# A change to a kernel

A Trainium2 kernel in Tile. Each change is traced through the code before it is run; then its result is given, and at the end why.

## The inputs

From the reference program:

~~~python
D_MODEL = 2048
BATCH = 1
SEQ = 256
DEPTH = 1
SSM_WIDTH = D_MODEL // 2
SSM_GROUP = 16
SSM_GROUPS = SSM_WIDTH // SSM_GROUP
SSM_STATE = 64
DT_MIN = 0.001
DT_MAX = 0.1
ATTN_HEADS = 8
HEAD_DIM = 128
ATTN_WIDTH = ATTN_HEADS * HEAD_DIM
MOBA_BLOCK = 256
MOBA_TOPK = 3
Q_BLOCK = 128
REL_BUCKETS = 32
REL_MAX_DIST = 128
D_FF = 4 * D_MODEL
N_MOD = 6
EPS = 1e-6
NEG_INF = -1e30
IN_WIDTH = SSM_WIDTH + 3 * ATTN_WIDTH + 2 * D_MODEL
kernel_name = "hybrid_s5_moba_gated_block"
_drawn_inputs = setup_inputs
def setup_inputs(seed: int = 0) -> dict:
    key = jax.random.key(seed)
    ks = jax.random.split(key, 24)
    f32 = jnp.float32
    nrm = lambda k, shape, s: jax.random.normal(k, shape, f32) * s
    n_idx = jnp.arange(SSM_STATE, dtype=f32)
    a_re = -0.5 + nrm(ks[4], (DEPTH, SSM_GROUPS, SSM_STATE), 0.01)
    a_im = math.pi * n_idx + nrm(ks[5], (DEPTH, SSM_GROUPS, SSM_STATE), 0.01)
    log_dt = jax.random.uniform(ks[6], (DEPTH, SSM_GROUPS), f32,
                                math.log(DT_MIN), math.log(DT_MAX))
    return {
        "x": nrm(ks[0], (BATCH, SEQ, D_MODEL), 1.0),
        "c": nrm(ks[1], (BATCH, D_MODEL), 1.0),
        "rel_bias": nrm(ks[2], (REL_BUCKETS, ATTN_HEADS), 0.5),
        "w_ada": nrm(ks[3], (DEPTH, D_MODEL, N_MOD * D_MODEL), 0.5 * D_MODEL ** -0.5),
        "b_ada": nrm(ks[7], (DEPTH, N_MOD * D_MODEL), 0.02),
        "norm_mix_g": 1.0 + nrm(ks[8], (DEPTH, D_MODEL), 0.02),
        "w_in": nrm(ks[9], (DEPTH, D_MODEL, IN_WIDTH), D_MODEL ** -0.5),
        "ssm_a_re": a_re,
        "ssm_a_im": a_im,
        "ssm_log_dt": log_dt,
        "ssm_b_re": nrm(ks[10], (DEPTH, SSM_GROUPS, SSM_STATE, SSM_GROUP), (2 * SSM_GROUP) ** -0.5),
        "ssm_b_im": nrm(ks[11], (DEPTH, SSM_GROUPS, SSM_STATE, SSM_GROUP), (2 * SSM_GROUP) ** -0.5),
        "ssm_c_re": nrm(ks[12], (DEPTH, SSM_GROUPS, SSM_GROUP, SSM_STATE), (2 * SSM_STATE) ** -0.5),
        "ssm_c_im": nrm(ks[13], (DEPTH, SSM_GROUPS, SSM_GROUP, SSM_STATE), (2 * SSM_STATE) ** -0.5),
        "ssm_d": nrm(ks[14], (DEPTH, SSM_WIDTH), 1.0),
        "w_glu": nrm(ks[15], (DEPTH, SSM_WIDTH, SSM_WIDTH), SSM_WIDTH ** -0.5),
        "b_glu": nrm(ks[16], (DEPTH, SSM_WIDTH), 0.02),
        "w_proj_ssm": nrm(ks[17], (DEPTH, SSM_WIDTH, D_MODEL), SSM_WIDTH ** -0.5),
        "w_proj_attn": nrm(ks[18], (DEPTH, ATTN_WIDTH, D_MODEL), ATTN_WIDTH ** -0.5),
        "w_out": nrm(ks[19], (DEPTH, D_MODEL, D_MODEL), D_MODEL ** -0.5),
        "norm_mlp_g": 1.0 + nrm(ks[20], (DEPTH, D_MODEL), 0.02),
        "w_ff1": nrm(ks[21], (DEPTH, D_MODEL, D_FF), D_MODEL ** -0.5),
        "w_ff2": nrm(ks[22], (DEPTH, D_FF, D_MODEL), D_FF ** -0.5),
        "norm_final_g": 1.0 + nrm(ks[23], (D_MODEL,), 0.02),
    }
def setup_inputs(seed=0):
    import zlib
    import numpy as np
    out = dict(_drawn_inputs(seed))
    spreads = {}
    factors = {'rel_bias': 3.412,
     'norm_mix_g': 8.0,
     'ssm_a_re': 64.0,
     'ssm_a_im': 64.0,
     'ssm_log_dt': 64.0,
     'ssm_b_re': 64.0,
     'ssm_b_im': 64.0,
     'ssm_c_re': 64.0,
     'ssm_c_im': 64.0,
     'w_glu': 2.732,
     'b_glu': 64.0,
     'norm_mlp_g': 6.184,
     'norm_final_g': 8.323}
    for name, (base, spread) in spreads.items():
        noise = np.random.default_rng([zlib.crc32(name.encode()), seed]).standard_normal(out[name].shape)
        drawn = base * np.exp(spread * noise) if base else spread * noise
        out[name] = __import__('jax').numpy.asarray(drawn.astype(out[name].dtype))
    for name, factor in factors.items():
        out[name] = (out[name] * factor).astype(out[name].dtype)
    return out
~~~

## The kernel

This version passes the check below. Parts that the changes do not touch are left out, as marked.

~~~python
import math
from contextlib import ExitStack, nullcontext
import numpy as np
import concourse.bacc as bacc
import concourse.bass as bass
import concourse.tile as tile
from concourse import mybir
from concourse.bass_utils import run_bass_kernel_spmd as _run
from concourse.masks import make_identity
F32 = mybir.dt.float32
F32R = mybir.dt.float32r
I32 = mybir.dt.int32
AF = mybir.ActivationFunctionType
OP = mybir.AluOpType
AX = mybir.AxisListType
P = 128
S = 256
D = 2048
KT = D // P
DFF = 8192
H = 8
EPS = 1e-6
NEG = -1e30
MAGIC = 12582912.0
LOG2E = 1.4426950408889634
LN2H = 0.693145751953125
LN2L = math.log(2.0) - LN2H
INV2PI = 1.0 / (2.0 * math.pi)
PI1 = 6.28125
PI2 = float(np.float32(np.round((2 * math.pi - PI1) * 2.0 ** 20) / 2.0 ** 20))
PI3 = 2 * math.pi - PI1 - PI2
SIN2PI = 2.0 * math.pi * (1.0 - 2.0 ** -21)
GELU_A = math.sqrt(0.044715)
GELU_B = math.sqrt(2.0 / math.pi)
VL = 383
OFF = 300
HOT = 4000
OF1 = 3000
SR1 = .3
SR2 = 1.4
SC = 1.0
NS = 2
SL = 6
R1 = 1.65
R2 = .95
R3 = .25
RS0 = .7
RS1 = .25
RS2 = .7
GR = (4, 6, 6)
PP = ((), (4,), (7,))
RAT = 1.5
RSS = .43
RPA = .75
RWO = .55
RM = .55
NP = 4
TW = 9
def _bucket_onehot():
    d = np.arange(256)
    nf = np.maximum(d, 1).astype(np.float32)
    large = 16 + (np.log(nf / np.float32(16)) / np.float32(math.log(8.0)) * np.float32(16)).astype(np.int32)
    b = np.where(d < 16, d, np.minimum(large, 31))
    oh = np.zeros((32, VL), np.float32)
    oh[b, 255 - d] = 1.0
    return oh
class Kern:
    def __init__(self, ctx, tc, a, out):
        self.tc, self.nc, self.a, self.out = tc, tc.nc, a, out
        e = ctx.enter_context
        self.cp = e(tc.tile_pool(name="cp", bufs=1))
        self.big = e(tc.tile_pool(name="big", bufs=1))
        self.wp = e(tc.tile_pool(name="wp", bufs=3))
        self.ps = e(tc.tile_pool(name="ps", bufs=1, space=bass.MemoryType.PSUM))
        self.dr = e(tc.tile_pool(name="dr", bufs=1, space=bass.MemoryType.DRAM))
        self.lanes = {}
        self.early = True
        self.last = self.gate = self.hgate = self.agate = None
        self.gates = []
        self.done = []
    def hot(self):
        return self.tc.high_priority(offset=HOT)
    def bank(self, name):
        return self.ps.tile([P, 512], F32, name=name, tag="mm", bufs=5)
    def aux(self, name):
        return self.ps.tile([P, 512], F32, name=name, tag="ax", bufs=3)
    def tmp(self, name):
        return self.bank(name) if self.early else self.aux(name)
    def slot(self, tag, shape, dt=F32, name=None):
        return self.big.tile(shape, dt, name=name or tag, tag=tag, bufs=1)
    def a2(self, name):
        self.ahl = self.slot("AHL", [P, KT, 2, S], F32R, name=name)
        self.ah, self.al = self.ahl[:, :, 0, :], self.ahl[:, :, 1, :]
    def after(self, ins=None):
        return self.tc.issue_after(ins.ins) if ins else nullcontext()
    def pin(self, ins):
        return self.tc.keep_in_program_order(ins)
    def lane(self, name, jobs, rate, credit=0.0):
        self.lanes[name] = [list(jobs), rate, credit]
    def step(self):
        for ln in self.lanes.values():
            ln[2] = min(ln[2] + ln[1], 3.0)
            while ln[0] and ln[2] >= 1.0:
                ln[2] -= 1.0
                ln[0].pop(0)()
    def flush(self, *names):
        for n in names or list(self.lanes):
            while self.lanes[n][0]:
                self.lanes[n][0].pop(0)()
    def load(self, src, kt, c0):
        w = self.wp.tile([P, 1024], F32, name="wraw", tag="wraw", bufs=7)
        self.last = self.nc.sync.dma_start(w, src[kt * P:(kt + 1) * P, c0:c0 + 1024])
        return w
    def split(self, hi, lo, src):
        with self.after(self.hgate):
            h = self.nc.scalar.copy(hi, src)
        with self.after(self.gate):
            s = self.nc.vector.tensor_sub(lo, src, hi.bitcast(F32))
        self.done.append((s, h))
        return s
    def stream(self, src, kts, c0, homes=None):
        for n, kt in enumerate(kts):
            with self.tc.high_priority(offset=OFF):
                w = self.load(src, kt, c0)
                if homes and n in homes:
                    hi, lo = homes[n]()
                else:
                    hi = self.wp.tile([P, 1024], F32R, name="whi", tag="whi", bufs=4)
                    lo = self.wp.tile([P, 1024], F32R, name="wlo", tag="wlo", bufs=4)
                self.gate, self.hgate = self.gates.pop(0) if self.gates else (None, None)
                self.split(hi, lo, w)
                self.gate = self.hgate = None
            yield kt, hi, lo
            self.step()
    def gemm_t(self, src, kts, c0, xh, xl, koff=0, mid=None):
        nc = self.nc
        banks = [self.bank(f"pt{b}") for b in range(4)]
        n = len(kts)
        for i, (kt, hi, lo) in enumerate(self.stream(src, kts, c0)):
            kx = kt - koff
            turn = None
            if isinstance(mid, dict):
                turn = mid[i]() if i in mid else None
            elif mid and i == n // 2:
                mid()
            for blk in range(8):
                o = banks[blk // 2][:, (blk % 2) * S:(blk % 2 + 1) * S]
                c = slice(blk * P, (blk + 1) * P)
                st, sp = i == 0 and blk % 2 == 0, i == n - 1
                with self.after(turn):
                    nc.tensor.matmul(o, hi[:, c], xh[:, kx, :], start=st, stop=False, skip_group_check=True)
                nc.tensor.matmul(o, hi[:, c], xl[:, kx, :], start=False, stop=False, skip_group_check=True)
                self.mm = nc.tensor.matmul(o, lo[:, c], xh[:, kx, :], start=False, stop=sp, skip_group_check=True)
        return banks
    def stream2(self, src, kts, c0):
        for k0 in kts[::2]:
            with self.tc.high_priority(offset=OFF):
                w = self.wp.tile([P, 1024], F32, name="wraw", tag="wraw", bufs=7)
                self.last = self.nc.sync.dma_start(
                    w.rearrange("p (k n) -> p k n", k=2),
                    src[k0 * P:(k0 + 2) * P, c0:c0 + 512].rearrange("(k p) n -> p k n", p=P))
                hi = self.wp.tile([P, 1024], F32R, name="whi", tag="whi", bufs=4)
                lo = self.wp.tile([P, 1024], F32R, name="wlo", tag="wlo", bufs=4)
                self.gate, self.hgate = self.gates.pop(0) if self.gates else (None, None)
                self.split(hi, lo, w)
                self.gate = self.hgate = None
            yield k0, hi, lo
            self.step()
    def gemm_w(self, src, kts, c0, x2):
        nc = self.nc
        banks = [self.bank(f"pw{b}") for b in range(4)]
        n = len(kts) // 2
        for i, (k0, hi, lo) in enumerate(self.stream2(src, kts, c0)):
            for b in range(4):
                for k in range(2):
                    c = slice(k * 512 + b * P, k * 512 + (b + 1) * P)
                    nc.tensor.matmul(banks[b], hi[:, c], x2[:, k0 + k].rearrange("p h s -> p (h s)"),
                                     start=i + k == 0, stop=False, skip_group_check=True)
                    self.mm = nc.tensor.matmul(banks[b][:, 0:S], lo[:, c], x2[:, k0 + k, 0, :], start=False,
                                               stop=i == n - 1 and k == 1, skip_group_check=True)
        return banks
    def homes(self, at, tags):
        st, out = {}, {}
        def pair(tag, j, n):
            if j == 0:
                st[tag] = self.slot(tag, [P, n, 2, 1024], F32R, name="w" + tag)
            return st[tag][:, j, 0], st[tag][:, j, 1]
        for tag in tags:
            n = {"VT": 2, "QT": 2, "AHL": 4}.get(tag, 1)
            for j in range(n):
                out[at] = lambda tag=tag, j=j, n=n: pair(tag, j, n)
                at += 1
        return out
    def gemm_h(self, src, kts, c0, xh, xl, homes, tail, side=3, turns=((), ())):
        nc = self.nc
        banks = [self.bank(f"pn{b}") for b in range(4)]
        n = len(kts)
        def dot(t, s, i, kt, hi, lo):
            at = [z for j, z in turns[t] if i >= j][-1:]
            o, tk, c = banks[t * 2 + s], slice(t * P, (t + 1) * P), slice(s * 512, (s + 1) * 512)
            with self.after(self.turned[at[0]] if at else last):
                nc.tensor.matmul(o, xh[:, kt, tk], hi[:, c], start=i == 0, stop=False)
            nc.tensor.matmul(o, xl[:, kt, tk], hi[:, c], start=False, stop=False)
            self.mm = nc.tensor.matmul(o, xh[:, kt, tk], lo[:, c], start=False, stop=i == n - 1)
        held, last = [], None
        for i, unit in enumerate(self.stream(src, kts, c0, homes)):
            for t in range(2):
                if t and i >= n - tail:
                    held.append((i,) + unit)
                    continue
                for s in range(2):
                    dot(t, s, i, *unit)
        last = self.mm
        yield banks
        for u in held[:tail - side]:
            for s in range(2):
                dot(1, s, *u)
        for s in range(2):
            for u in held[tail - side:]:
                dot(1, s, *u)
        yield banks
    def gemm_e(self, src, kts, c0, xh, xl, homes, koff):
        nc = self.nc
        n = len(kts)
        def dot(o, t, c, i, kt, hi, lo, last=None):
            tk, kx = slice(t * P, (t + 1) * P), kt - koff
            with self.after(last):
                nc.tensor.matmul(o, xh[:, kx, tk], hi[:, c], start=i == 0, stop=False)
            nc.tensor.matmul(o, xl[:, kx, tk], hi[:, c], start=False, stop=False)
            self.mm = nc.tensor.matmul(o, xh[:, kx, tk], lo[:, c], start=False, stop=i == n - 1)
        first = [(self.bank("pe0"), slice(0, 512)), (self.aux("pe1"), slice(512, 1024))]
        held = []
        for i, unit in enumerate(self.stream(src, kts, c0, homes)):
            held.append((i,) + unit)
            for o, c in first:
                dot(o, 0, c, *held[-1])
        last = self.mm
        yield first
        then = []
        for name, c in (("pe2", slice(0, 512)), ("pe3", slice(512, 768)), ("pe4", slice(768, 1024))):
            o = (self.aux(name) if name == "pe3" else self.bank(name))[:, 0:c.stop - c.start]
            for u in held:
                dot(o, 1, c, *u, last=last)
            then.append((o, c))
        yield then
    def gemm_n(self, src, kts, c0, xh, xl, koff=0, tail=1):
        nc = self.nc
        banks = [self.bank(f"pn{b}") for b in range(4)]
        n = len(kts)
        held, prev = [], None
        for i, unit in enumerate(self.stream(src, kts, c0)):
# ... lines 252 to 270 left out
    def ada_first(self, j, half, done):
# ... lines 272 to 275 left out
        def load(i):
            w = st[i] = self.wp.tile([P, 1024], F32, name="wraw", tag="wraw", bufs=7)
            with self.after(self.last):
                ld = nc.sync.dma_start(w, self.a["wan"][j, half, i])
            if self.early:
                self.last = ld
# ... lines 282 to 297 left out
        def spread():
            pc = self.tmp("adac")
            with self.after(None if half < 2 else self.mm):
                for k in range(2):
                    self.adac = nc.tensor.matmul(pc[:, k:k + 1], st["acc"][:, k * P:(k + 1) * P],
                                                 (self.ones if half < 2 else self.one)[:, 0:1], start=True, stop=True)
            done(pc[:, 0:2])
        units = [(lambda i=i: load(i), lambda i=i: total(i)) for i in range(4)]
        return units if half < 2 else units + [(lambda: None, spread)]
    def ada_job(self, vec, k0, n, done):
        nc, v = self.nc, self.nc.vector
        pc = self.cp.tile([P, 2 * n], F32, name="pc", tag=f"pc{n}", bufs=3)
        st = {}
        def load(i):
            w = st[i] = self.wp.tile([P, 1024], F32, name="wraw", tag="wraw", bufs=7)
            r0 = vec * D + (k0 + i // 2) * P
            with self.after(self.last):
                ld = nc.sync.dma_start(w, self.a["wat"][r0:r0 + P, (i % 2) * 1024:(i % 2 + 1) * 1024])
            if self.early:
                self.last = ld
        def total(i):
            w = st.pop(i)
            with self.after(self.agate or (None if self.early else self.done[-1][0])):
                v.scalar_tensor_tensor(w, w, 1.0, self.cb[:, (i % 2) * 1024:(i % 2 + 1) * 1024], op0=OP.mult,
                                       op1=OP.mult, accum_out=pc[:, i:i + 1])
            if i == 2 * n - 1:
                s = self.cp.tile([P, n], F32, name="pcs", tag=f"pcs{n}", bufs=2)
                v.tensor_add(s, pc[:, 0::2], pc[:, 1::2])
                done(s)
        return [(lambda i=i: load(i), lambda i=i: total(i)) for i in range(2 * n)]
    def ahead(self, units):
        def job(i):
            if i < len(units):
                units[i][0]()
            if i:
                units[i - 1][1]()
        return [lambda i=i: job(i) for i in range(len(units) + 1)]
    def ada_bcast(self, cols, dst, gate=None):
        p = self.aux("adab")
        for i in range(4):
            with self.after(gate):
                self.nc.tensor.transpose(p[:, i * P:(i + 1) * P], cols[:, i:i + 1].to_broadcast([P, P]), self.ident)
        self.nc.scalar.copy(dst, p)
    def col(self, name, n):
        return self.cp.tile([P, n], F32, name=name, tag=name)
# ... lines 343 to 363 left out
    def rows(self):
        nc, a = self.nc, self.a
        self.cols = self.col("cols", 136)
        nc.gpsimd.dma_start(self.cols, a["cols"])
        self.gmix = self.cols[:, 0:16]
        self.gmlp = self.cols[:, 16:32]
        self.bglu = self.cols[:, 32:40]
        self.bada = [self.cols[:, 40 + 16 * i:56 + 16 * i] for i in range(6)]
    def load_x(self):
        self.x = self.slot("X16", [P, 2, D], name="x")
        def piece(t, c):
            with self.after(None if self.early else self.last):
                self.nc.sync.dma_start(self.x[:, t, c], self.a["x"][0, t * P:(t + 1) * P, c])
        return [lambda t=t, c=c: piece(t, slice(c, c + 1024)) for c in (0, 1024) for t in range(2)]
    def rstd(self, ss, n, name):
        nc = self.nc
        v = self.cp.tile([P, n], F32, name=name + "v", tag=name + "v")
        s = self.cp.tile([P, n], F32, name=name + "s", tag=name + "s")
        t = self.cp.tile([P, n], F32, name=name + "t", tag=name + "t")
        nc.vector.tensor_scalar(v, ss, 1.0 / D, EPS, op0=OP.mult, op1=OP.add)
        self.sq_last = nc.scalar.activation(s, v, AF.Sqrt)
        nc.vector.reciprocal(s, s)
        nc.vector.scalar_tensor_tensor(t, s, -0.5, s, op0=OP.mult, op1=OP.mult)
        nc.vector.tensor_mul(t, t, v)
        self.rs_last = nc.vector.scalar_tensor_tensor(s, t, 1.5, s, op0=OP.add, op1=OP.mult)
        return s
# ... lines 390 to 406 left out
    def make_h1(self, kts, A, B):
        nc, v = self.nc, self.nc.vector
        for ks in self.pairs(kts):
            o = slice(ks[0], ks[-1] + 1)
            x = self.x[:, o, :]
            with self.after(None if self.early else self.done[-1][0]):
                v.tensor_mul(x, x, self.R[:, None, :].to_broadcast([P, 2, S]))
            h = self.big.tile([P, 2, S], F32, name="htmp", tag="htmp", bufs=1)
            for k, kt in enumerate(ks):
                nc.scalar.activation(h[:, k, :], self.x[:, kt, :], AF.Identity, scale=A[:, kt:kt + 1],
                                     bias=B[:, kt:kt + 1])
            self.split(self.ah[:, o, :], self.al[:, o, :], h)
    def bias_prep(self):
# ... lines 420 to 422 left out
        rb = self.cp.tile([32, H], F32, name="rb", tag="rb")
# ... lines 424 to 431 left out
        self.scr = self.dr.tile([P, VL], F32, name="scr")
        nc.gpsimd.dma_start(self.scr, vec)
    def bias_load(self):
        self.tz = self.slot("S5", [P, H, S], name="tz")
        s = self.scr
        for g in range(8):
            src = bass.AP(tensor=s.tensor, offset=s.offset + 127 - 16 * g, ap=[[H * VL - 1, 16], [VL, H], [1, S]])
            self.nc.gpsimd.dma_start(self.tz[16 * g:16 * g + 16], src)
# ... lines 440 to 460 left out
    def ssm_params(self):
# ... lines 462 to 497 left out
        AB = self.col("AB", 128)
        A = AB.rearrange("p (c k j) -> p c k j", c=2, k=2)
# ... lines 500 to 528 left out
    def ssm_load(self):
        self.spar = self.s4[:, 0:96]
        self.nc.gpsimd.dma_start(self.spar, self.a["spar"][:, 0:96])
        self.d2 = self.col("d2", 32)
        self.nc.gpsimd.dma_start(self.d2, self.a["spar"][:, 96:128])
    def ssm_load_bc(self):
        self.cmp = self.slot("S5", [P, 4, 32, 16], name="cmp")
        self.ct = self.rt0[:, 0:1024].rearrange("p (i j c) -> p i j c", i=2, c=16)
        with self.after(self.last):
            self.nc.sync.dma_start(self.cmp[:, 0:2], self.a["bt"])
        with self.after(self.last):
            self.nc.sync.dma_start(self.ct, self.a["ct"])
    def ssm_cc(self):
        self.cc = self.slot("QT", [P, 2, 32, 4, 16], name="cc")
        for i in range(2):
            self.nc.scalar.activation(self.cc[:, i, :, 0, :], self.ct[:, i], AF.Copy, scale=1.0 - 2.0 * i)
# ... lines 545 to 559 left out
    def parts(self, build, part):
        ops = []
        def job(i):
            if i == 0:
                ops.extend(build(part))
            with self.after(self.done[-1][0]):
                for op in ops[2 * i:2 * i + 2]:
                    op()
        return [lambda i=i: job(i) for i in range(3)]
# ... lines 569 to 582 left out
    def ssm_build2(self, i, b):
        nc = self.nc
        self.VT = self.bp.rearrange("p i j s c -> p i j (s c)")
        p = self.aux("trv")
        for k in range(8):
            for h in range(2):
                q = slice(64 * h, 64 * h + 64)
                nc.tensor.matmul(p[q, k * 64:(k + 1) * 64], self.VT[q, i, 8 * b + k, :], self.ident[q, q],
                                 start=True, stop=True)
        nc.scalar.copy(self.VT[:, i, 8 * b:8 * b + 8, :], p.rearrange("q (k n) -> q k n", n=64))
    def ssm_build3(self, part):
        c = self.cc
        A1, A2 = [(self.Are[:, k], self.Aim[:, k]) for k in range(2)]
        if part == 0:
            return self.cmul(c[:, 0, :, 1], c[:, 1, :, 1], *A1, c[:, 0, :, 0], c[:, 1, :, 0], neg=True)
        else:
            return self.cmul(c[:, 0, :, 2:4], c[:, 1, :, 2:4], *A2, c[:, 0, :, 0:2], c[:, 1, :, 0:2], neg=True)
    def ssm_build4(self):
        nc, v = self.nc, self.nc.vector
        def diag():
            self.RT = self.slot("RT", [P, 32, 64], name="rt")
            v.tensor_mul(self.RT, self.id2[:, None, :].to_broadcast([P, 32, 64]),
                         self.d2[:, :, None].to_broadcast([P, 32, 64]))
        def spread(b):
            nr = self.tt[:, b % 2].rearrange("p (i j s c) -> p i j s c", i=2, s=4, c=16)
            for i in range(2):
                nc.scalar.copy(nr[:, i], self.cmp[:, 2 + i, 8 * b:8 * b + 8, None, :].to_broadcast([P, 8, 4, 16]))
# ... lines 610 to 624 left out
        def first():
            diag()
            spread(0)
        def rest(b):
            if b < 3:
                spread(b + 1)
            block(b)
        return [first] + [lambda b=b: rest(b) for b in range(4)]
    def ssm_builds(self):
        return ([self.ssm_load_bc] + [lambda: None] * 2 + [self.ssm_cc]
                + sum([self.parts(self.ssm_build1, i) for i in range(4)], [])
                + sum([self.parts(self.ssm_build3, i) for i in (0, 1)], [])
                + [lambda i=i, b=b: self.ssm_build2(i, b) for i in range(2) for b in range(4)] + self.ssm_build4())
    def pairs(self, kts):
        return [kts[i:i + 2] for i in range(0, len(kts), 2)]
    def make_h_t(self, x, kts):
        for ks in self.pairs(kts):
            p = self.tmp("trh")
            for k, kt in enumerate(ks):
                for t in range(2):
                    self.nc.tensor.transpose(p[:, k * S + t * P:k * S + (t + 1) * P],
                                             x[:, t, kt * P:(kt + 1) * P], self.ident)
            yield p
    def make_h(self, x, kts, A, B, pre=None):
        nc = self.nc
        self.h_lo = []
        pre = iter(pre or self.make_h_t(x, kts))
        for ks in self.pairs(kts):
            p = next(pre)
            h = self.big.tile([P, 2, S], F32, name="htmp", tag="htmp", bufs=1)
            for k, kt in enumerate(ks):
                nc.scalar.activation(h[:, k, :], p[:, k * S:(k + 1) * S], AF.Identity,
                                     scale=A[:, kt:kt + 1], bias=B[:, kt:kt + 1])
            o = slice(ks[0], ks[-1] + 1)
            self.h_lo.append(self.split(self.ah[:, o, :], self.al[:, o, :], h[:, 0:len(ks), :]))
    def attn1(self, h):
# ... lines 661 to 669 left out
        st = self.cp.tile([P, 6], F32, name="ast", tag="ast", bufs=2)
# ... lines 671 to 677 left out
    def attn2(self, h):
        nc = self.nc
        s, pT = self.asc[:, h % 2, 0:384], self.asc[:, h % 2, 384:768]
        p2 = self.aux("ptr")
        for i in range(3):
            nc.tensor.transpose(p2[:, i * P:(i + 1) * P], s[:, i * P:(i + 1) * P], self.ident)
        nc.scalar.copy(pT, p2[:, 0:384])
    def attn3(self, h):
        nc = self.nc
        pT = self.asc[:, h % 2, 384:768]
        p3 = self.aux("pav")
        hs = slice(h * P, (h + 1) * P)
        nc.tensor.matmul(p3[:, 0:S], self.v[:, 0, hs], pT[:, 0:S], start=True, stop=True)
        nc.tensor.matmul(p3[:, P:S], self.v[:, 1, hs], pT[:, S:384], start=False, stop=True,
                         skip_group_check=True)
        nc.scalar.copy(self.yatt[:, h, :], p3[:, 0:S])
    def attn_jobs(self):
        def job(*fs):
            def run():
                for f, h in fs:
                    f(h)
            return run
        jobs = [job((self.attn1, 0)), job((self.attn1, 1))]
        for h in range(H):
            jobs.append(job((self.attn2, h)))
            jobs.append(job((self.attn3, h), (self.attn1, h + 2)) if h + 2 < H else job((self.attn3, h)))
        return jobs
    def hop(self, out, q):
        for j4 in range(4):
            for s in range(4):
                for h in range(2):
                    u = self.U2[64 * h + 16 * s:64 * h + 16 * s + 16, j4, :]
                    y = (self.yT if out else self.uT)[32 * j4 + 16 * h:32 * j4 + 16 * h + 16, s]
                    y = y.rearrange("p k c -> p (k c)")
                    q.dma_start(*((y, u) if out else (u, y)))
    def hop_in(self):
        self.U2 = self.slot("S4", [P, 4, 512], name="u2")
        self.hop(False, self.nc.gpsimd)
    def hop_out(self):
        self.yT = self.slot("S3", [P, 4, 8, 64], name="yT")
        self.hop(True, self.nc.gpsimd)
    def ssm_start(self):
        self.rw = self.slot("SV", [P, 4, 512], name="rw")
        self.sri = self.slot("S5", [P, 2, 2, 512], name="sri")
        self.nc.vector.memset(self.sri.rearrange("p e i (j c) -> p (e i j) c", c=64)[:, :, 0:1], 0.0)
    def ssm_table(self, b):
        nc, v = self.nc, self.nc.vector
        if b == 0:
            self.tbl = self.slot("S3", [P, 2, 2, 512], name="tbl")
        cs, sn = self.tbl[:, b % 2, 0], self.tbl[:, b % 2, 1]
        v.tensor_mul(sn.rearrange("p (k c) -> p k c", c=64), self.cvec[:, None, :].to_broadcast([P, 8, 64]),
                     self.g[:, b::4, None].to_broadcast([P, 8, 64]))
        nc.scalar.activation(cs, sn, AF.Identity, bias=self.mpos)
        nc.scalar.activation(cs, cs, AF.Identity, bias=self.mneg)
        v.tensor_sub(cs, sn, cs)
    def ssm_trig(self, b):
        nc = self.nc
        cs, sn = self.tbl[:, b % 2, 0], self.tbl[:, b % 2, 1]
        nc.scalar.activation(sn, cs, AF.Sin, scale=SIN2PI)
        nc.scalar.activation(cs, cs, AF.Abs)
        nc.scalar.activation(cs, cs, AF.Sin, scale=-2.0 * math.pi, bias=self.hpi)
# ... lines 739 to 741 left out
        pr, pi = self.aux("vr"), self.aux("vi")
        for i, p in ((0, pr), (1, pi)):
            for k in range(8):
                c = slice(k * 64, (k + 1) * 64)
                for h in range(2):
                    q = slice(64 * h, 64 * h + 64)
                    nc.tensor.matmul(p[q, c], self.VT[q, i, 4 * k + b, :], self.U2[q, b, c], start=True, stop=True)
        wr, wi, t1, dk = [self.rw[:, i] for i in range(4)]
        v.tensor_mul(dk.rearrange("p (k c) -> p k c", c=64), self.cone[:, None, :].to_broadcast([P, 8, 64]),
                     self.mag4[:, b::4, None].to_broadcast([P, 8, 64]))
        v.tensor_mul(wr, pr, cs)
        v.tensor_mul(wi, pr, sn)
        v.tensor_mul(t1, pi, sn)
        v.tensor_add(wr, wr, t1)
        v.tensor_mul(t1, pi, cs)
        v.tensor_sub(wi, t1, wi)
    def ssm_scan(self, b):
        v = self.nc.vector
        cs, sn = self.cur
        wr, wi, t1, dk = [self.rw[:, i] for i in range(4)]
        sr, si = self.sri[:, b % 2, 0], self.sri[:, b % 2, 1]
        for w in (wr, wi):
            v.tensor_tensor_scan(w, dk, w, 0.0, op0=OP.mult, op1=OP.add)
        f = lambda z: z.rearrange("p (j c) -> p j c", c=64)
        lo = lambda z: f(z)[:, :, 0:63]
        hi = lambda z: f(z)[:, :, 1:64]
        v.tensor_mul(hi(sr), lo(wr), lo(cs))
        v.tensor_mul(lo(t1), lo(wi), lo(sn))
        v.tensor_sub(hi(sr), hi(sr), lo(t1))
        v.tensor_mul(hi(si), lo(wr), lo(sn))
        v.tensor_mul(lo(t1), lo(wi), lo(cs))
        v.tensor_add(hi(si), hi(si), lo(t1))
    def ssm_ys(self, b):
        nc = self.nc
        p = self.aux("ys")
        for k in range(8):
            c = slice(k * 64, (k + 1) * 64)
            j = 4 * k + b
            for i in range(3):
                for h in range(2):
                    q = slice(64 * h, 64 * h + 64)
                    if i < 2:
                        nc.tensor.matmul(p[q, c], self.cc[q, i, j].rearrange("p s c -> p (s c)"),
                                         self.sri[q, b % 2, i, c], start=i == 0, stop=False)
                    else:
                        nc.tensor.matmul(p[q, c], self.RT[q, j, :], self.U2[q, b, c], start=False, stop=True)
        nc.scalar.copy(self.U2[:, b, :], p)
    def ssm_gelu(self):
        nc, v = self.nc, self.nc.vector
        for h in range(4):
            y = self.U2[:, h, :]
            t = self.big.tile([P, 512], F32, name="gt", tag="htmp", bufs=1)
            with self.after(self.done[-1][1]):
                nc.scalar.activation(t, y, AF.Square, scale=GELU_A)
            v.scalar_tensor_tensor(t, t, 1.0, y, op0=OP.add, op1=OP.mult)
            nc.scalar.activation(t, t, AF.Tanh, scale=GELU_B)
            nc.scalar.activation(t, t, AF.Identity, scale=0.5, bias=self.half)
            v.tensor_mul(y, t, y)
    def body(self):
        nc, a, v = self.nc, self.a, self.nc.vector
        with self.hot():
            self.s4 = self.slot("S4", [P, 2048], name="s4")
            self.tz0 = self.slot("T", [P, 2048], name="tz0")
            rc = self.tz0[:, 1408:1424]
            nc.sync.dma_start(rc, a["ccol"])
            self.ones = self.s4[:, 128:256]
            v.memset(self.ones, 1.0)
            self.eps = self.col("epsc", 1)
            v.memset(self.eps, EPS)
            nc.scalar.activation(self.col("dum0", 1), self.eps, AF.Silu)
            x = self.x = self.slot("X16", [P, KT, S], name="xt")
            for i in range(4):
                nc.sync.dma_start(x[:, 4 * i:4 * i + 4, :], a["xt"][:, 4 * i:4 * i + 4, :])
            self.cz = self.tz0[:, 1536:2048].rearrange("p (k m) -> p k m", k=KT)
            nc.gpsimd.memset(self.cz, 0.0)
            nc.scalar.activation(rc, rc, AF.Silu)
            v.tensor_copy(self.cz[:, :, 0], rc)
            self.rt0 = self.slot("RT", [P, 2048], name="rt0")
            self.cz2 = self.rt0[:, 1024:1536].rearrange("p (k m) -> p k m", k=KT)
            self.one = self.col("one", 1)
            v.memset(self.one, 1.0)
            nc.gpsimd.tensor_copy(self.cz2, self.cz)
            self.ident = self.col("ident", P)
            make_identity(nc, self.ident)
            self.rows()
            self.ssm_load()
        self.consts()
        A1, B1 = self.col("A1", KT), self.col("B1", KT)
        A2, B2 = self.col("A2", KT), self.col("B2", KT)
        def fin_scale(vec, A, g, k0, n):
            s = slice(k0, k0 + n)
            def f(acc):
                v.tensor_add(A[:, s], acc, self.bada[vec][:, s])
                v.scalar_tensor_tensor(A[:, s], A[:, s], 1.0, g()[:, s], op0=OP.add, op1=OP.mult)
            return f
        def fin_shift(vec, B, k0, n):
            s = slice(k0, k0 + n)
            return lambda acc: v.tensor_add(B[:, s], acc, self.bada[vec][:, s])
        def mod1(k0, n):
            return (self.ada_job(1, k0, n, fin_scale(1, A1, lambda: self.gmix, k0, n))
                    + self.ada_job(0, k0, n, fin_shift(0, B1, k0, n)))
        def mod2(ch):
            return (self.ada_job(4, 4 * ch, 4, fin_scale(4, A2, lambda: self.gmlp, 4 * ch, 4))
                    + self.ada_job(3, 4 * ch, 4, fin_shift(3, B2, 4 * ch, 4)))
        groups = []
        for n in GR:
            groups.append((sum(GR[:len(groups)]), n))
        def modn(half):
            return (self.ada_first(1, half, fin_scale(1, A1, lambda: self.gmix, 2 * half, 2))
                    + self.ada_first(0, half, fin_shift(0, B1, 2 * half, 2)))
        def modp(q, k0):
            return (self.ada_first(1, q, fin_scale(1, A1, lambda: self.gmix, k0, 2))
                    + self.ada_first(0, q, fin_shift(0, B1, k0, 2)))
        first = modn(0)
        def run(i, j):
            for ld, tot in first[i:j]:
                ld()
                tot()
        win = a["w_in"][0]
        nf = len(first)
        with self.tc.high_priority(offset=OF1):
            self.norm1()
            self.a2("ah")
            run(0, nf)
            self.make_h1(range(0, 2), A1, B1)
            self.gates = [(None, None)] + [(None, self.done[-1][1])] * 2
            self.cb = self.col("cb", D)
            for i in range(4):
                self.ada_bcast(rc[:, 4 * i:4 * i + 4], self.cb[:, 512 * i:512 * i + 512], self.adac)
            self.ssm_params()
            self.bias_prep()
        rest = modn(1)
        def second(i):
            with self.tc.high_priority(offset=OF1):
                for ld, tot in rest[4 * i:4 * i + 4]:
                    ld()
                    tot()
                if i == 0:
                    return self.adap
                self.make_h1(range(2, 4), A1, B1)
                self.gates = self.done[-1:]
        self.early = False
        self.qk = self.slot("S1", [P, 2, 8, S], name="qk")
        self.v = self.slot("SV", [P, 2, 1024], name="v")
        self.uT = self.slot("S3", [P, 4, 8, 64], name="uT")
        def qk_evac(i, banks, add):
            for b in range(4):
                d = self.qk[:, i, 2 * b:2 * b + 2, :]
                src = banks[b].rearrange("p (k s) -> p k s", s=S)
                if add:
                    v.tensor_add(d, d, src)
                else:
                    nc.scalar.copy(d, src)
        def v_evac(banks, add):
            for b in range(4):
                d = self.v[:, b // 2, (b % 2) * 512:(b % 2 + 1) * 512]
                if add:
                    v.tensor_add(d, d, banks[b])
                else:
                    nc.scalar.copy(d, banks[b])
        def u_evac(banks, add):
            for b in range(4):
                d = self.uT[:, :, 2 * b:2 * b + 2, :]
                src = banks[b].rearrange("p (k c s) -> p s k c", k=2, s=4)
                if add:
                    v.tensor_add(d, d, src)
                else:
                    nc.scalar.copy(d, src)
        gpart = {}
        def g_evac(banks, add):
            if add:
                self.ga = self.slot("X16", [P, KT, S], name="ga")
            else:
                gpart["p"] = self.slot("S4", [P, 8, S], name="gp")
            for b in range(4):
                s = slice(2 * b, 2 * b + 2)
                src = banks[b].rearrange("p (k s) -> p k s", s=S)
                if add:
                    v.tensor_add(self.ga[:, s, :], gpart["p"][:, s, :], src)
                else:
                    nc.scalar.copy(gpart["p"][:, s, :], src)
        g1t = {}
        def gcol(vec, ch, acc):
            s = self.cp.tile([P, 4], F32, name="gc", tag=f"gc{ch}", bufs=1)
            v.tensor_add(s, acc, self.bada[vec][:, 4 * ch:4 * ch + 4])
            return s
        def fin_g1(ch):
            def f(acc):
                g1t[ch] = gcol(2, ch, acc)
            return f
        def g1_row(ch):
            while ch not in g1t:
                self.lanes["ada"][0].pop(0)()
            if ch == 0:
                g1t["t"] = self.slot("S4", [P, D], name="g1b")
            self.ada_bcast(g1t[ch], g1t["t"][:, ch * 512:(ch + 1) * 512])
        late = self.ahead(mod2(0) + mod2(1) + sum([self.ada_job(2, 4 * ch, 4, fin_g1(ch)) for ch in range(4)], [])
                          + mod2(2) + mod2(3))
        def qkvu(which, g0, g1):
            kts = range(groups[g0][0], sum(groups[g1]))
            mid = {1: lambda: second(0), 2: lambda: second(1)} if (which, g0) == (0, 0) else (lambda: need(g1)) if g1 > g0 else None
            need(g0)
            if which < 2:
                qk_evac(which, self.gemm_t(win, kts, 1024 + 1024 * which, self.ah, self.al, mid=mid), g0)
            elif which == 2:
                v_evac(self.gemm_n(win, kts, 3072, self.ah, self.al), g0)
            elif which == 4:
                g_evac(self.gemm_t(win, kts, 4096, self.ah, self.al, mid=mid), g0)
            else:
                u_evac(self.gemm_t(win, kts, 0, self.ah, self.al), g0)
        ready = []
        def hjob(k0):
            def f():
                self.make_h1(range(k0, k0 + 2), A1, B1)
                ready.append(k0)
            return f
        def need(g):
            while 2 * len(ready) < sum(GR[1:g + 1]):
                self.lanes["ada"][0].pop(0)()
            if g:
                self.lanes["ada"][1] = R2 if g < len(GR) - 1 else R3
            if g == len(GR) - 1:
                self.lanes["ssm"][1] = SR2
        chain = [lambda: None] * 3
        for g in range(1, len(GR)):
            k0, n = groups[g]
            rows = mod1(k0, n - 2 * len(PP[g]))
            cols = sum([modp(2 + sum(PP, ()).index(q), 2 * q) for q in PP[g]], [])
            units = [u for _, _, u in sorted([((i + .5) / len(z), m, u) for m, z in enumerate((rows, cols))
                                              for i, u in enumerate(z)], key=lambda e: e[:2])]
            chain += self.ahead(units) + [hjob(k0 + i) for i in range(0, n, 2)]
        self.lane("ada", chain + late, R1)
        self.lane("ssm", [lambda: None] * SL + self.ssm_builds(), SR1, SC)
        for u in ((0, 0, 0), (1, 0, 0), (2, 0, 0), (3, 0, 0), (4, 0, 1), (3, 1, 1), (2, 1, 1), (1, 1, 1), (0, 1, 2),
                  (4, 2, 2), (3, 2, 2)):
            qkvu(*u)
        self.flush("ssm")
        self.bias_load()
        self.hop_in()
        self.lane("tab", [lambda: None] * 4 + [lambda: self.ssm_table(0), lambda: self.ssm_table(1),
                                               lambda: self.ssm_trig(0), lambda: self.ssm_trig(1)], 0.7)
        qkvu(1, 2, 2)
        qkvu(2, 2, 2)
        self.flush("tab")
        ga = self.ga
        self.asc = ga[:, 8:14, :].rearrange("p k s -> p (k s)").rearrange("p (i n) -> p i n", i=2)
        self.yatt = self.slot("T", [P, 8, S], name="yatt")
        gb = self.slot("S1", [P, KT, S], name="gb")
        def scan(b):
            self.ssm_scan(b)
        def table(b):
            self.ssm_table(b)
            self.ssm_trig(b)
        bgl = []
        for b in range(4):
            bgl += [lambda b=b: self.ssm_in(b), lambda b=b: scan(b)]
            if b:
                bgl.append(lambda b=b: self.ssm_ys(b - 1))
            if b < 2:
                bgl.append(lambda b=b: table(b + 2))
        bgl.append(lambda: self.ssm_ys(3))
        bgl.append(self.ssm_gelu)
        bgl.append(self.hop_out)
        self.lane("m", self.attn_jobs() + [self.ssm_start], RAT, 1.0)
        self.lanes["ada"][1] = RS0
        def to_ssm():
            self.flush("m")
            self.lane("m", bgl, RSS)
            self.lanes["ada"][1] = RS1
        for i in range(1, 4):
            if i == 3:
                self.lanes["ada"][1] = RS2
            dst, c0 = ((ga, 4096), (ga, 5120), (gb, 6144), (gb, 7168))[i]
            banks = self.gemm_t(win, range(KT), c0, self.ah, self.al, mid=to_ssm if i == 1 else None)
            for b in range(4):
                nc.scalar.copy(dst[:, (i % 2) * 8 + 2 * b:(i % 2) * 8 + 2 * b + 2, :],
                               banks[b].rearrange("p (k s) -> p k s", s=S))
        self.flush("m")
        self.lanes["ada"][1] = RPA
        def sig(t, q):
            d = t[:, 4 * q:4 * q + 4, :].rearrange("p k s -> p (k s)")
            with self.after(self.done[-1][1]):
                nc.scalar.activation(d, d, AF.Sigmoid)
        self.lane("sig", [lambda t=t, q=q: sig(t, q) for t in (gb, ga) for q in range(4)], 1.0)
        yh = self.slot("SV", [P, 8, S], F32R, name="yh")
        yl = self.slot("S5", [P, 8, S], F32R, name="yl")
        for k in range(4):
            self.split(yh[:, 2 * k:2 * k + 2], yl[:, 2 * k:2 * k + 2], self.yatt[:, 2 * k:2 * k + 2])
        def proj_attn(cg):
            banks = self.gemm_t(a["w_proj_attn"][0], range(8), cg * 1024, yh, yl)
            for b in range(4):
                d = gb[:, cg * 8 + 2 * b:cg * 8 + 2 * b + 2, :].rearrange("p k s -> p (k s)")
                v.tensor_mul(d, d, banks[b])
        proj_attn(0)
        yy = self.slot("VT", [P, 2, 8, S], F32R, name="yy")
        yT = self.yT.rearrange("p s k c -> p k s c")
        sc4 = lambda z: z.rearrange("p k (s c) -> p k s c", s=4)
        self.gate, self.hgate = self.done[-4]
        for k in range(4):
            self.split(sc4(yy[:, 0, 2 * k:2 * k + 2]), sc4(yy[:, 1, 2 * k:2 * k + 2]), yT[:, 2 * k:2 * k + 2])
        self.gate = self.hgate = None
        banks = self.gemm_t(a["w_glu"][0], range(8), 0, yy[:, 0], yy[:, 1])
        gg = self.slot("QT", [P, 2, 8, S], F32R, name="gg")
        sg = self.slot("T", [P, 4, 2, S], name="sg")
        for b in range(4):
            t = sg[:, b]
            for k in range(2):
                nc.scalar.activation(t[:, k], banks[b][:, k * S:(k + 1) * S], AF.Sigmoid,
                                     bias=self.bglu[:, 2 * b + k:2 * b + k + 1])
            s = slice(2 * b, 2 * b + 2)
            v.tensor_mul(sc4(t), sc4(t), yT[:, s])
            self.split(gg[:, 0, s], gg[:, 1, s], t)
        proj_attn(1)
        self.a2("mh")
        mh, ml = self.ah, self.al
        for cg in range(2):
            banks = self.gemm_t(a["w_proj_ssm"][0], range(8), cg * 1024, gg[:, 0], gg[:, 1])
            for b in range(4):
                s = slice(cg * 8 + 2 * b, cg * 8 + 2 * b + 2)
                d = ga[:, s, :]
                dk = d.rearrange("p k (c s) -> p k s c", s=4)
                v.tensor_mul(dk, dk, banks[b].rearrange("p (k s c) -> p k s c", k=2, s=4))
                v.tensor_add(d, d, gb[:, s, :])
                self.split(mh[:, s], ml[:, s], d)
        self.lane("x", self.load_x(), .25, -.5)
        self.lane("g1", [lambda ch=ch: g1_row(ch) for ch in range(4)], .25)
        self.lanes["ada"][1] = RWO
        x1 = self.x
        xs = self.slot("S1", [P, 2, D], name="xs")
        sq = self.col("sq", 8)
        for cg in range(2):
            if cg:
                self.pin(nc.scalar.activation(self.col("dum1", 1), self.eps, AF.Sqrt))
            if cg:
                parts = self.gemm_h(a["w_out"][0], range(KT), cg * 1024, mh, ml, self.homes(
                    KT - TW, ("VT", "QT", "T", "SV", "S3", "RT", "S5")), TW,
                                    turns=((), ((KT - 3, 1),)))
                banks = next(parts)
            else:
                banks = self.gemm_n(a["w_out"][0], range(KT), cg * 1024, mh, ml)
            self.flush("x", "g1")
            def add1(t):
                with self.hot():
                    for b in (2 * t, 2 * t + 1):
                        c = slice(cg * 1024 + (b % 2) * 512, cg * 1024 + (b % 2) * 512 + 512)
                        tmp = xs[:, t, c]
                        self.pin(v.tensor_mul(tmp, banks[b], g1t["t"][:, c]))
                        self.pin(v.tensor_add(x1[:, t, c], x1[:, t, c], tmp))
                        self.square = nc.scalar.activation(tmp, x1[:, t, c], AF.Square,
                                             accum_out=sq[:, t * 4 + cg * 2 + b % 2:t * 4 + cg * 2 + b % 2 + 1])
            if cg == 0:
                add1(0)
                add1(1)
        rs2, self.turned = {}, {}
        def scale2(c, t):
            o, i_ = xs[:, t, c * 512:(c + 1) * 512], x1[:, t, c * 512:(c + 1) * 512]
            return v.tensor_scalar(o, i_, rs2[t], None, op0=OP.mult)
        scaled, roots = {}, {}
        def norm2(t, turn):
            add1(t)
            turn()
            with self.hot():
                ss = self.col(f"ss2{t}", 1)
                self.pin(v.reduce_sum(ss, sq[:, 4 * t:4 * t + 4], axis=AX.X))
                rs2[t] = self.rstd(ss, 1, f"r2{t}")
                roots[t] = self.sq_last
                scaled[t] = [scale2(c, t) for c in range(2)][0]
                trh = []
                for c in range(2):
                    trh.append(self.tmp("trh"))
                    for k in range(4):
                        kt = 4 * c + k
                        self.turned[2 * t + c] = nc.tensor.transpose(
                            trh[c][:, k * P:(k + 1) * P], xs[:, t, kt * P:(kt + 1) * P], self.ident)
            def piece(c):
                tk = slice(t * P, (t + 1) * P)
                with self.hot():
                    h = self.big.tile([P, 4, P], F32, name="htmp", tag="htmp", bufs=1)
                    for k in range(4):
                        kt = 4 * c + k
                        nc.scalar.activation(h[:, k], trh[c][:, k * P:(k + 1) * P], AF.Identity,
                                             scale=A2[:, kt:kt + 1], bias=B2[:, kt:kt + 1])
                    self.split(mh[:, 4 * c:4 * c + 4, tk], ml[:, 4 * c:4 * c + 4, tk], h)
                return self.done[-1]
            return piece
        piece0 = norm2(0, lambda: None)
        h00 = piece0(0)
        next(parts)
        h01 = []
        piece1 = norm2(1, lambda: h01.append(piece0(1)))
        h01 = h01[0]
        piece1(0)
        h1 = piece1(1)[0]
        self.gates = [(None, None)] + [(scaled[0], None)] * 2 + [(scaled[0], roots[0])] * 2 + [(h01[0], h00[1])]
        self.gates += [(scaled[1], self.square), (scaled[1], roots[1])]
        g2b = self.slot("S3", [P, D], name="g2b")
        def fin_g2(ch):
            return lambda acc: self.ada_bcast(gcol(5, ch, acc), g2b[:, ch * 512:(ch + 1) * 512])
        late2 = self.ahead(sum([self.ada_job(5, 4 * ch, 4, fin_g2(ch)) for ch in range(4)], []))
        w1, w2 = a["w_ff1"][0], a["w_ff2"][0]
        ffs = {}
# ... lines 1143 to 1188 left out
        def last2(t, o, c, q, keep=None):
            keep = keep or (lambda ins: ins)
            d = acc[:, t, c]
            with self.hot():
                keep(v.tensor_mul(d, o, g2b[:, c]))
                keep(v.tensor_add(x1[:, t, c], x1[:, t, c], d))
                nc.scalar.activation(d, x1[:, t, c], AF.Square, accum_out=fq[:, q:q + 1])
# ... lines 1196 to 1270 left out
_INS = ["x", "rel_bias", "w_in", "w_glu", "w_proj_ssm", "w_proj_attn", "w_out", "w_ff1", "w_ff2", "norm_final_g"]
def _layouts(i):
# ... lines 1273 to 1280 left out
    return {"xt": f("x").T.reshape(KT, P, S).transpose(1, 0, 2), "wat": f("w_ada").T,
            "cols": np.concatenate(cols).T, "spar": np.concatenate(spar).T,
            "ccol": f("c").reshape(KT, P).T,
            "wan": np.stack([f("w_ada")[:, j * D:(j + 1) * D].reshape(4, 4, P, 8, 256).transpose(3, 0, 2, 1, 4)
                             [[0, 1, *sum(PP, ())]].reshape(-1, 4, P, 1024) for j in (0, 1)]),
            "bt": np.stack(b, 1), "ct": np.stack(c, 1)}
def kernel(**inputs):
# ... lines 1288 to 1292 left out
    for name, arr in host.items():
        arrays[f"in_{name}_dram"] = arr
        aps[name] = nc.dram_tensor(f"in_{name}_dram", arr.shape, mybir.dt.from_np(arr.dtype),
                                   kind="ExternalInput").ap()
    out = nc.dram_tensor("out_0_dram", (1, S, D), F32, kind="ExternalOutput").ap()
# ... lines 1298 to 1302 left out
~~~

## The check

Each version is built for the chip and then run in the instruction-level simulator with its race detector on. The run must end, and the outputs must be finite and agree with the reference within bounds. A version can fail by a data race, a semaphore race, a deadlock, NaN or inf, wrong values, a read of memory that it has not written, or a refusal by the build. The simulator fills memory that was never written with NaN and refuses most reads of bytes that still belong to an earlier tile. Tile gives a tile its slot at its first write; tiles of one tag take their slots in the order in which the code first writes them, while other ready work may be reordered; a deadlock over slots is found when the kernel is built.

## Change 1, to the kernel above

~~~diff
--- before.py
+++ after.py
@@ -36,11 +36,11 @@
 OFF = 300
 HOT = 4000
 OF1 = 3000
-SR1 = .3
+SR1 = .7
 SR2 = 1.4
 SC = 1.0
 NS = 2
-SL = 6
+SL = 3
 R1 = 1.65
 R2 = .95
 R3 = .25
@@ -48,7 +48,7 @@
 RS1 = .25
 RS2 = .7
 GR = (4, 6, 6)
-PP = ((), (4,), (7,))
+PP = ((), (3, 4), ())
 RAT = 1.5
 RSS = .43
 RPA = .75
~~~

### Trace

1. Diff, in order.
 - `SR1` .3 to .7: starting rate of lane "ssm", so the ssm jobs (tiles `cmp`, `ct`, `cc`, `bp`, `RT`) are emitted sooner.
 - `SL` 6 to 3: three fewer empty jobs ahead of them.
 - `PP` to `((), (3, 4), ())`: which column pairs use `ada_first`. It touches the host array "wan", the `n` given to `mod1` (tags `pc{n}`, `pcs{n}`), and the length of `chain` in lane "ada".

2. Do the new pairs still cover every column and index "wan" correctly? `sum(PP, ())` is (3, 4), so the "wan" selection is [0, 1, 3, 4], again four entries. Group 1 (k0=4, n=6): `mod1(4, 2)` gives columns 4-5, `modp(2, 6)` gives 6-7 and `modp(3, 8)` gives 8-9. Group 2: `mod1(10, 6)` gives 10-15, with `cols` empty, so `len(z)` is never divided by. Coverage is complete.

3. Are the new shapes sound? For n=2, `pc` is [P, 4], and the strided add gives [P, 2] at i==3. For n=6 it is [P, 12] and the add gives [P, 6]. Tags pc2, pcs2, pc6 and pcs6 cost some hundreds of bytes per partition. The total cannot be formed here; the growth is small.

4. ssm lane, 32 builds after the SL blanks: the first step has credit 1.0+.7=1.7 and pops one blank; `ssm_load_bc` becomes the fourth job, near step 5. Its DMA into `ct` lies in tile `rt0`, where Tile tracks accesses. The bodies of `ssm_params`, `ssm_build1` and `block`, and the reader of `cz2`, are left out, so nothing is concluded about slot reuse there.

5. Lane "ada" emits the code that writes `self.ah`. Does each `make_h1` still come before its readers? Count group 1's chain. `ada_first` with half >= 2 returns 4+1=5 units, so each `modp` is 10.
 - Before: rows 16 + cols 10 = 26 units, `ahead` gives 27 jobs, plus 3 blanks = 30; `hjob(4)` is job 31.
 - After: rows `mod1(4, 2)` = 4+4 = 8, cols 20, 28 units, `ahead` 29 jobs, plus 3 = 32; `hjob(4)` is job 33, `hjob(6)` 34, `hjob(8)` 35.

6. The first reader of k-tile 4 is `qkvu(4, 0, 1)`: `kts = range(0, 10)`, `need(0)` pops nothing, and `mid` is `need(1)`, called only at `i == n // 2`, i = 5. But kt=4 is reached at i=4, one trip earlier, with `xh[:, kx, :]` at kx=4. Nothing in `gemm_t` forces `hjob(4)` by then; only the lane rate does.

7. Count steps before unit i=4. `stream` calls `self.step()` once per unit on resumption. The calls (0,0,0), (1,0,0), (2,0,0) and (3,0,0) run four units each: 16 steps. Units 0 to 3 of (4,0,1) add 4: 20 steps. Part of `gemm_n` is left out; its printed loop makes one pass over four units. `second()` handles its own list `rest` and pops no lane job.

8. Jobs popped: R1 = 1.65 from credit 0, and credit before popping stays below 2.65, so the cap of 3.0 never binds. First trips: 1.65 pops 1; 2.30 pops 2 (total 3); 1.95 pops 1 (4); 2.60 pops 2 (6). Step 10 totals 16. Step 19 gives 31.35, total 31. Step 20 is nominally 33.0, exactly on the edge.

9. Does float arithmetic reach 33? 1.65 × 2^52 is 7430939385161318.4, stored as ...318, so the double lies 0.4 × 2^-52 below 1.65. That integer and 2^52 are even, so every sum below 4 and every subtraction of 1.0 is exact. After 20 steps the sum is 33 − 8 × 2^-52. The twentieth step ends with credit just under 1.0, and 32 jobs have run. Job 33, `hjob(4)`, has not.

10. Consequence at i=4: the matmuls with `xh[:, 4, :]` and `xl[:, 4, :]` are traced while only `make_h1(range(0, 2))` and `(range(2, 4))` have written AHL. In the earlier version job 31 was past by step 19. Tile derives dependencies from access history, so this read finds no writer of k-tile 4, and the later `make_h1(4, 6)` becomes a write after that read. No wait can bring the data first. At i=5, `need(1)` catches up, too late for kt=4.

11. Ranking: the read of `ah`/`al` k-tile 4 before its write holds on any schedule. An unwritten slot holds NaN; bytes of an earlier tile would be refused. Either way the first event is the unwritten read. The ssm acceleration is only a possible further risk. The forecast is failure by reading memory not yet written, with NaN as the nearest alternative label.

Verdict before the run: it reads memory that it has not written, or goes out of bounds (chance of passing: 5 in 100).

### Result

The version read memory that it had not written, or went out of bounds.

~~~text
RuntimeError: Attempt to read data for sbuf tensor ah_149 (id: 30) accessed memory that's uninitialized
~~~

## Trying a fix

Steps 6 to 10 found this fault: the uninitialized read of `ah_149` fits k-tile 4, read at i=4 while `need(1)` waits for i=5. A repair must force `need(g1)` at group `g1`'s first k-tile; `qkvu` does this at any lane rate.

~~~diff
--- before.py
+++ after.py
@@ -940,5 +940,5 @@
         def qkvu(which, g0, g1):
             kts = range(groups[g0][0], sum(groups[g1]))
-            mid = {1: lambda: second(0), 2: lambda: second(1)} if (which, g0) == (0, 0) else (lambda: need(g1)) if g1 > g0 else None
+            mid = {1: lambda: second(0), 2: lambda: second(1)} if (which, g0) == (0, 0) else {groups[g1][0] - groups[g0][0]: lambda: need(g1)} if g1 > g0 else None
             need(g0)
             if which < 2:
~~~

`need(1)` now runs at i=4, before that trip's matmuls, and pops jobs 33 to 35, all `hjob` calls. For `(0, 1, 2)` the key is 10 - 4 = 6, as before. `need` returns None, which `after` accepts. `R2` starts one trip earlier, but `need(2)` still forces its jobs. The main remaining risk is the faster ssm lane reusing slots in left-out code; it weighs moderately. Chance of passing: 85 in 100.

The patched version passed the check.

The pass fits the cause, and the patch cures the fault: `need(1)` now emits the missing writes before k-tile 4's reader (not run on a chip). Group 1's three `hjob` calls are emitted one trip earlier than they would be without the patch; the change stays whole. "A repair must force `need(g1)` at group `g1`'s first k-tile" is too strong: `chain = [lambda: None] * 2` would make `hjob(4)` job 32, popped at step 20, though by timing alone.

## Why change 1 failed

The deciding rule, that the write must be emitted before its reader, comes from Tile, which derives dependencies from the accesses in the order in which the code emits them. Before the change the late call of `need(1)` was already there, and only the lane's rate protected these lines. A chip would be harmed too (not run): in the code's order the matmul reads leftover bytes and the write comes after.

The trace in hindsight. The forecast was right, and steps 5 to 9 decided it; their counts hold on recount. Step 4 is false in "32 builds after the SL blanks": `ssm_builds` returns 1+2+1+12+6+8+5 = 35 jobs, 33 without its two blanks. That does not touch the finding. Step 4 also left slot reuse open because bodies are left out. The patched version keeps `SR1 = .7` and `SL = 3` and passes, so the faster ssm lane, named in step 11 as a possible further risk, brought no second fault in this check. Step 7 relied on the printed loop header of the partly left-out `gemm_n`. The failing run settles step 11's choice between an unwritten slot and another tile's bytes: "uninitialized".

To carry over. When a change alters how many queued jobs precede a producer that a rate-driven lane emits, the lane's rate, or the steps before the producer's first reader, recount its job number against those steps, in floating point at an exact edge. Where the count falls short, a forced catch-up, here `need(g1)` at `n // 2`, must come before that reader in the code's order; where the count suffices, the order holds by the rate alone.
